# A change to a kernel

A Trainium2 kernel in Tile. Each change is traced through the code before it is run; then its result is given, and at the end why.

## The inputs

From the reference program:

~~~python
D_MODEL = 1024
BATCH = 1
SEQ = 512
DEPTH = 1
HEAD_DIM = 64
N_MOBA_HEADS = 6
N_SB_HEADS = 6
N_MEM_HEADS = 4
MOBA_WIDTH = N_MOBA_HEADS * HEAD_DIM
SB_WIDTH = N_SB_HEADS * HEAD_DIM
MEM_WIDTH = N_MEM_HEADS * HEAD_DIM
N_MEM = 256
MOBA_BLOCK = 256
MOBA_TOPK = 3
MOBA_QCHUNK = 64
SB_QBLOCK = 128
N_BUCKETS = 32
MAX_DISTANCE = 128
N_GROUPS = 4
EXPERTS_PER_GROUP = 8
N_EXPERTS = N_GROUPS * EXPERTS_PER_GROUP
EXPERT_TOPK = 2
D_EXPERT = 512
MOE_BLOCK = 256
N_BRANCH = 3
PROJ_WIDTH = 3 * MOBA_WIDTH + 3 * SB_WIDTH + MEM_WIDTH + N_BRANCH * D_MODEL
DEEPNORM_ALPHA = (2.0 * DEPTH) ** 0.25
DEEPNORM_BETA = (8.0 * DEPTH) ** -0.25
LN_EPS = 1e-5
NEG = -1e30
kernel_name = "hybrid_moba_stickbreak_memxattn_hiermoe_deepnorm"
_drawn_inputs = setup_inputs
def setup_inputs(seed: int = 0) -> dict:
    key = jax.random.key(seed)
    ks = jax.random.split(key, 20)
    f32 = jnp.float32
    L, D = DEPTH, D_MODEL
    def nrm(k, shape, scale):
        return jax.random.normal(k, shape, f32) * scale
    return {
        "x": nrm(ks[0], (BATCH, SEQ, D), 1.0),
        "mem": nrm(ks[1], (BATCH, N_MEM, D), 1.0),
        "w_in": nrm(ks[2], (L, D, PROJ_WIDTH), D ** -0.5),
        "w_mem_kv": nrm(ks[3], (L, D, 2 * MEM_WIDTH), D ** -0.5),
        "rel_bias": nrm(ks[4], (N_BUCKETS, N_MOBA_HEADS), 0.5),
        "w_br_moba": nrm(ks[5], (L, MOBA_WIDTH, D), MOBA_WIDTH ** -0.5),
        "w_br_sb": nrm(ks[6], (L, SB_WIDTH, D), SB_WIDTH ** -0.5),
        "w_br_mem": nrm(ks[7], (L, MEM_WIDTH, D), MEM_WIDTH ** -0.5),
        "w_out": nrm(ks[8], (L, D, D), D ** -0.5 * DEEPNORM_BETA),
        "ln1_g": 1.0 + nrm(ks[9], (L, D), 0.02),
        "ln1_b": nrm(ks[10], (L, D), 0.02),
        "w_router_group": nrm(ks[11], (L, D, N_GROUPS), D ** -0.5),
        "b_router_group": nrm(ks[12], (L, N_GROUPS), 0.01),
        "w_router_expert": nrm(ks[13], (L, D, N_EXPERTS), D ** -0.5),
        "b_router_expert": nrm(ks[14], (L, N_EXPERTS), 0.01),
        "w_gate": nrm(ks[15], (L, N_EXPERTS, D, D_EXPERT), D ** -0.5),
        "w_up": nrm(ks[16], (L, N_EXPERTS, D, D_EXPERT), D ** -0.5),
        "w_down": nrm(ks[17], (L, N_EXPERTS, D_EXPERT, D), D_EXPERT ** -0.5 * DEEPNORM_BETA),
        "ln2_g": 1.0 + nrm(ks[18], (L, D), 0.02),
        "ln2_b": nrm(ks[19], (L, D), 0.02),
    }
def setup_inputs(seed=0):
    import zlib
    import numpy as np
    out = dict(_drawn_inputs(seed))
    spreads = {}
    factors = {'b_router_group': 7.592, 'b_router_expert': 7.561, 'ln2_g': 2.913, 'ln2_b': 2.842}
    for name, (base, spread) in spreads.items():
        noise = np.random.default_rng([zlib.crc32(name.encode()), seed]).standard_normal(out[name].shape)
        drawn = base * np.exp(spread * noise) if base else spread * noise
        out[name] = __import__('jax').numpy.asarray(drawn.astype(out[name].dtype))
    for name, factor in factors.items():
        out[name] = (out[name] * factor).astype(out[name].dtype)
    return out
~~~

## The kernel

This version passes the check below. Parts that the changes do not touch are left out, as marked.

~~~python
import math
from contextlib import ExitStack
import numpy as np
import concourse.bass as bass
import concourse.tile as tile
from concourse import mybir
from concourse._compat import with_exitstack
from concourse.masks import make_identity
F32 = mybir.dt.float32
F32R = mybir.dt.float32r
BF16 = mybir.dt.bfloat16
I32 = mybir.dt.int32
# ... lines 13 to 16 left out
PSUM = bass.MemoryType.PSUM
DRAM = bass.MemoryType.DRAM
P = 128
S = 512
D = 1024
KT = D // P
TT = S // P
NE = 32
FE = 512
ALPHA = 2.0 ** 0.25
EPS = 1e-5
NEG = -1e30
N_EARLY = 7
WB, LOOK = 2, 1
F_M, F_A, F_B = 3.9, 3.9, 3.9
# ... lines 32 to 42 stand in the diff
OUT = ((0, 0), (0, 1), (1, 0), (1, 1), (2, 0), (3, 0), (2, 1), (3, 1))
ORDER = "G0 G1 T0 G2 L0 T1 G30 L1 R0 G31 A0 T2 L2 T3 R1 L3 R2 A1 R3 A2 A3"
@with_exitstack
def layer(ctx, tc, xT, xn, memT, w_qk, w_v, w_mk, w_mv, w_g, w_o, rb, oh, ln, wr, br,
          we, cst, out):
    nc = tc.nc
    ve, sc, pe, gp = nc.vector, nc.scalar, nc.tensor, nc.gpsimd
    def pool(name, bufs=1, space=None, side=None, waits=None):
        kw = dict(name=name, bufs=bufs)
        if waits is not None:
            kw["reuse_waits"] = waits
        if space is not None:
            kw["space"] = space
        if side is not None:
# ... lines 57 to 59 left out
    ident = cpool.tile([P, P], F32, name="ident")
    make_identity(nc, ident)
    sc.preload_act_table_set("natural_log_exp_and_others")
# ... lines 63 to 69 left out
    ps = pstk.enter_context(pool("ps1", space=PSUM))
# ... lines 71 to 75 left out
    xh = xp.tile([P, KT, S], F32R, name="xh")
    xl = xp.tile([P, KT, S], F32R, name="xl")
    yh = yp.tile([P, KT, S], F32R, name="yh")
    yl = yp.tile([P, KT, S], F32R, name="yl")
# ... lines 80 to 82 left out
    ve.tensor_copy(identb, ident)
    maskb = cpool.tile([P, P], BF16, name="maskb")
    def split(dst_h, dst_l, src, eng=None):
        if eng is ve:
            ve.tensor_copy(dst_h, src)
        else:
            sc.copy(dst_h, src)
        (gp if eng is gp else ve).tensor_tensor(out=dst_l, in0=src, in1=dst_h.bitcast(F32), op=ALU.subtract)
    def bank(tag):
        return ps.tile([P, 512], F32, name=tag, tag=tag, bufs={"pj": 3, "z": 4, "y": 1}[tag])
    def wload(src, cols=1024, keep=None, parts=1):
        raw = wp.tile([P, 1024], F32, name="wraw", tag="wraw", bufs=3)
        if keep is not None:
# ... lines 96 to 99 left out
        for i in range(parts):
            r = slice(i * cols // parts, (i + 1) * cols // parts)
            jobs.last = nc.sync.dma_start(raw[:, r], src[:, r])
            split(h[:, r], l[:, r], raw[:, r], None if keep is None else gp)
        return h, l
    def mm3(o, pairs, start=True, stop=True):
        n = len(pairs)
        for i, (lh, ll, rh, rl) in enumerate(pairs):
# ... lines 108 to 110 left out
    class Jobs:
        def __init__(self):
            self.jobs, self.pos, self.gen, self.loaded = [], 0, None, {}
        def add(self, name, src, body, cols=1024):
            self.jobs.append((name, src, cols, body))
# ... lines 116 to 118 left out
        def step(self):
            if self.pos >= len(self.jobs):
                return None
            if self.gen is None:
# ... lines 123 to 131 left out
        def fill(self, us):
            while us > 0:
                c = self.step()
                if c is None:
                    return
                us -= c
        def finish(self, name):
            last = max(i for i, j in enumerate(self.jobs) if j[0] == name)
            while self.pos <= last:
                self.step()
    jobs = Jobs()
    def proj_T(rhs_h, rhs_l, n, done):
        def body(w):
            o = bank("pj")
            for k in range(0, KT, 2):
                mm3(o[:, :n], [(w[0][:, j * P:(j + 1) * P], w[1][:, j * P:(j + 1) * P], rhs_h[:, j, :], rhs_l[:, j, :])
                               for j in (k, k + 1)], start=k == 0, stop=k == KT - 2)
# ... lines 149 to 151 left out
    def put_q(res):
        def done(o):
            for a in range(2):
                qh = ap.tile([P, S], F32R, name="qh", tag="qh", bufs=4)
                ql = ap.tile([P, S], F32R, name="ql", tag="ql", bufs=4)
                own, oth = H[a], H[1 - a]
                sc.mul(qh[own], o[own], 0.125)
                ve.scalar_tensor_tensor(out=ql[own], in0=o[own], scalar=0.125, in1=qh[own].bitcast(F32),
                                        op0=ALU.mult, op1=ALU.subtract)
                ve.tensor_copy(qh[oth], qh[own].bitcast(F32))
                ve.tensor_copy(ql[oth], ql[own].bitcast(F32))
                res.append((qh, ql))
        return done
    def put_k(res, n=S, dst=None):
        def done(o):
            for a in range(2):
                kk = ap.tile([P, S], F32R, name="kk", tag="kk", bufs=4) if dst is None else dst[a]
                sc.copy(kk[H[a], :n], o[H[a], :n])
                res.append(kk)
            for a in range(2):
                own, oth = H[a], H[1 - a]
                ve.tensor_tensor(out=res[a][oth, :n], in0=o[own, :n], in1=res[a][own, :n].bitcast(F32), op=ALU.subtract)
        return done
    def add_v(name, first, v):
        acc = {}
        def chunk(s, c):
            def body(w):
                for t in (2 * s, 2 * s + 1):
# ... lines 180 to 185 left out
                    if c == 3:
                        sc.copy(v[:, t, :], acc[t][:, :384])
# ... lines 188 to 192 left out
    def put_y(i, yps):
        sc.copy(yh[:, i, :], yps)
        ve.tensor_tensor(out=yl[:, i, :], in0=yps, in1=yh[:, i, :].bitcast(F32), op=ALU.subtract)
    last_exp = [None]
    class Soft:
        def __init__(self, q, k, v, vcol, ytile, i, bias):
            self.q, self.k, self.v, self.vcol, self.ytile, self.i, self.bias = q, k, v, vcol, ytile, i, bias
            self.w = 256 if bias is None else (i + 1) * P
        def scores(self):
# ... lines 202 to 204 left out
            for a in range(2):
# ... lines 206 to 210 left out
                src = o[:, :w]
                if self.bias is not None:
                    ve.tensor_tensor(out=s_[:, :w], in0=src, in1=self.bias[a][:, :w][:, ::-1], op=ALU.add)
                    src = s_[:, :w]
# ... lines 215 to 219 left out
        def turn(self):
            w = self.w
            self.pT = []
            for a in range(2):
                tp = bank("z")
                for j in range(w // P):
                    pe.transpose(tp[:, j * P:(j + 1) * P], self.p[a][:, j * P:(j + 1) * P], ident)
                pT = ap.tile([P, 512], F32, name="pT", tag="pT", bufs=6)
                sc.copy(pT[:, :w], tp[:, :w])
                self.pT.append(pT)
# ... lines 230 to 294 left out
    for c in range(2):
        raw = mp.tile([P, 1024], F32, name="mraw", tag="mraw", bufs=2)
        n = FIRST[c]
        for i in range(0, 4, 4 // n):
            ks, r = slice(4 * c + i, 4 * c + i + 4 // n), slice(i * 256, (i + 4 // n) * 256)
            nc.sync.dma_start(raw[:, r], memT[:, c * 1024 + i * 256:c * 1024 + (i + 4 // n) * 256])
            split(mh[:, ks, :], ml[:, ks, :], raw[:, r].rearrange("p (k t) -> p k t", t=256))
# ... lines 302 to 305 left out
    for k2 in range(4):
# ... lines 307 to 310 left out
        split(xh[:, 2 * k2:2 * k2 + 2, :], xl[:, 2 * k2:2 * k2 + 2, :], raw.rearrange("p (k t) -> p k t", t=S),
              None if k2 % 2 else gp)
    jobs.finish("mem")
# ... lines 314 to 325 left out
    def add_gate(n):
        def done(o):
            t = gpool.tile([P, S], F32, name="gt", tag="gt", bufs=N_EARLY)
            after(sc.activation(out=t, in_=o, func=AF.Sigmoid), last_exp[0])
# ... lines 330 to 344 left out
    def bias():
        ve.memset(rbt[32:33, :], 1.0)
        sc.dma_start(rbt[0:32, :], rb)
        sc.dma_start(oht, oh)
# ... lines 349 to 351 left out
        sc.dma_start(scr, vrow)
        sc.dma_start(bh[:, :, 0:256], bass.AP(scr.tensor, scr.offset, [[1, P], [384, 6], [1, 256]]))
        sc.dma_start(far, scr[:, 382:383].rearrange("h c -> c h").to_broadcast([P, 6]))
        gp.tensor_copy(bh[:, :, 256:512], far.unsqueeze(2).to_broadcast([P, 6, 256]))
# ... lines 356 to 364 left out
    jobs.finish("qm0")
    for pr in range(2):
        jobs.finish(f"qm{pr}")
# ... lines 368 to 371 left out
    for pr in range(3):
        jobs.finish(f"a{pr}")
        if pr == 0:
            jobs.finish("va")
        for i in range(TT):
            advance(Soft(qa[pr], ka[pr], va, 128 * pr, pr, i, (bh[:, 2 * pr, :], bh[:, 2 * pr + 1, :])), F_A)
    for pr in range(3):
        jobs.finish(f"b{pr}")
        if pr == 0:
            jobs.finish("vb")
# ... lines 382 to 388 left out
    x1 = x1pool.tile([P, TT, D], F32, name="x1")
    ring2 = ctx.enter_context(pool("ring2", bufs=RB, side="right", waits="tile"))
# ... lines 391 to 395 left out
    def add_branch(ct):
        def body(w):
            acc = gpool.tile([P, S], F32, name="macc", tag="macc", bufs=1)
            tmp = gpool.tile([P, S], F32, name="mtmp", tag="mtmp", bufs=1)
            for b, ks in enumerate((range(0, 3), range(3, 6), range(6, 8))):
                g = gts[3 * ct + b]
# ... lines 402 to 404 left out
                if b == 0:
                    ve.tensor_tensor(out=acc, in0=o, in1=g, op=ALU.mult)
                else:
                    ve.tensor_tensor(out=tmp, in0=o, in1=g, op=ALU.mult)
                    ve.tensor_tensor(out=acc, in0=acc, in1=tmp, op=ALU.add)
                yield 1.8
            p = mpool if ct < 6 else wo2[0]
            mg[ct] = (p.tile([P, S], F32R, name="mgh", tag="mgh", bufs=2),
                      p.tile([P, S], F32R, name="mgl", tag="mgl", bufs=2))
            split(mg[ct][0], mg[ct][1], acc)
        jobs.add(f"br{ct}", w_g[4 * ct + 3], body)
    def add_out(ct):
        def body(w):
            mh_, ml_ = mg[ct]
            for t in range(TT):
                ts = slice(t * P, (t + 1) * P)
                for c in range(2):
                    r = slice(c * 512, (c + 1) * 512)
                    o = bank("z")
                    mm3(o, [(mh_[:, ts], ml_[:, ts], w[0][:, r], w[1][:, r])])
                    if ct == 0:
                        ve.scalar_tensor_tensor(out=x1[:, t, r], in0=x1[:, t, r], scalar=ALPHA, in1=o,
                                                op0=ALU.mult, op1=ALU.add)
# ... lines 428 to 430 left out
        jobs.add(f"o{ct}", w_o[ct], body)
    g = N_EARLY
    for ct in range(6):
        while g < 3 * ct + 3:
            add_gate(g)
            g += 1
        add_branch(ct)
        if 0 < ct < 5:
            add_out(ct - 1)
# ... lines 440 to 446 left out
    def ring():
        k = nring[0] % (RA + RB + RC + RD)
        nring[0] += 1
        if k < RB:
            return ring2.tile([P, HALF], F32, name="r2", tag="r2")
        if k < RA + RB:
            return ring1.tile([P, HALF], F32, name="r1", tag="r1")
        if k < RA + RB + RC:
            return ring3.tile([P, HALF], F32, name="r3", tag="r3")
        return ring4.tile([P, HALF], F32, name="r4", tag="r4")
    def fetch(e, j, c, t=None):
        t = ring() if t is None else t
        if isinstance(e, int):
            cuts = (0, HALF // 2, HALF) if (e, j, c) == (NE - 1, 2, 1) else (0, HALF)
            for a, b in zip(cuts, cuts[1:]):
                after(nc.sync.dma_start(t[:, a:b], we[e, j, :, c * HALF + a:c * HALF + b]), lastw[0])
        else:
# ... lines 464 to 474 stand in the diff
    brt = op.tile([P, 40], F32, name="brt")
    for ct in range(6):
        jobs.finish(f"br{ct}")
        if ct == 3:
            lastw[0] = jobs.last
            for i in range(2):
                after(nc.sync.dma_start(lnb[:, i, :], ln[i:i + 1, :].to_broadcast([P, D])), lastw[0])
            after(nc.sync.dma_start(wrt, wr), lastw[0])
# ... lines 483 to 489 stand in the diff
    wo2[0] = ostk.enter_context(pool("wo2", side="right", waits="tile"))
    wo = [wload(w_o[k], keep=wo2[0]) for k in (4, 5, 6, 7)]
    jobs.finish("br7")
    lastw[0] = jobs.last
    pstk.close()
    ps = ctx.enter_context(pool("ps2", space=PSUM, waits="tile"))
    def bank3(tag):
        return ps.tile([P, 512], F32, name=tag, tag=tag, bufs={"gu": 2, "dn": 2, "xgp": 1, "ht": 1, "cb": 2}[tag])
    half = cpool.tile([P, 1], F32, name="half")
    ve.memset(half, -0.5)
    rw = op.tile([P, TT, 96], F32, name="rw")
    sm = op.tile([P, TT, 8], F32, name="sm")
    def norm(t, sm, gb, sp):
        v, x = sm[:, t, :], x1[:, t, :]
        ve.tensor_scalar(out=v[:, 2:3], in0=v[:, 0:1], scalar1=v[:, 1:2], scalar2=-1.0 / D, op0=ALU.add, op1=ALU.mult)
        sq = sp.tile([P, D], BF16, name="sq", tag="sq", bufs=1)
        sc.activation(out=sq, in_=x, func=AF.Square, bias=v[:, 2:3], accum_out=v[:, 3:4])
        ve.tensor_scalar(out=v[:, 4:5], in0=v[:, 3:4], scalar1=1.0 / D, scalar2=EPS, op0=ALU.mult, op1=ALU.add)
        gp.tensor_tensor(out=v[:, 5:6], in0=v[:, 4:5], in1=half, op=ALU.pow)
        for i in range(2):
            h = slice(i * 512, (i + 1) * 512)
            ve.scalar_tensor_tensor(out=x[:, h], in0=x[:, h], scalar=v[:, 2:3], in1=gb[:, 0, h],
                                    op0=ALU.add, op1=ALU.mult)
        for i in range(2):
            h = slice(i * 512, (i + 1) * 512)
            ve.scalar_tensor_tensor(out=x[:, h], in0=x[:, h], scalar=v[:, 5:6], in1=gb[:, 1, h],
                                    op0=ALU.mult, op1=ALU.add)
    wstk.close()
    ring1 = ctx.enter_context(pool("ring1", bufs=RA, waits="tile"))
    xbp = ctx.enter_context(pool("xb", waits="tile"))
    rpool = ctx.enter_context(pool("rout", waits="tile"))
    gpool2 = ctx.enter_context(pool("slots", waits="tile"))
    cs = rpool.tile([P, CW], F32, name="cs")
# ... lines 523 to 533 stand in the diff
    tok1, npair, lim, tile0 = cs[:, 128:132], cs[:, 132:148], cs[:, 148:180], cs[:, 180:184]
    trib = rpool.tile([P, P], BF16, name="trib")
    oneb = rpool.tile([P, P], BF16, name="oneb")
    ve.tensor_copy(trib, cs2[:, 0:128])
    ve.memset(oneb, 1.0)
    e64b = rpool.tile([P, NE], BF16, name="e64b")
    ve.tensor_copy(e64b, cs2[:, 128:160])
    gmx = rpool.tile([P, TT, 16, 3], F32, name="gmx")
    d0 = rpool.tile([P, TT, 2, 16], F32, name="d0")
    ab = rpool.tile([P, TT, NE], BF16, name="ab")
    wk = rpool.tile([P, TT, 2, 2], F32, name="wk")
    oh2 = rpool.tile([P, TT, 2, NE], F32, name="oh2")
    dst = rpool.tile([P, TT, 2], F32, name="dst")
    i32 = i128[:, 0:NE]
    def turn_x(t):
        xts = []
        for c in range(2):
            tp = bank3("gu")
            xt = op.tile([P, 4, P], F32, name="xt", tag="xt", bufs=XTB)
            for j in range(4):
                k = 4 * c + j
                pe.transpose(tp[:, j * P:(j + 1) * P], x1[:, t, k * P:(k + 1) * P], ident)
            sc.copy(xt.rearrange("p k t -> p (k t)"), tp)
            xts.append(xt)
        return xts
    def route(t, xts):
        lp = bank3("cb")[:, 0:40]
        for k in range(KT):
            pe.matmul(lp, xts[k // 4][:, k % 4, :], wrt[:, k * 40:(k + 1) * 40], start=k == 0, stop=k == KT - 1)
# ... lines 563 to 566 left out
        ve.tensor_tensor(out=lg, in0=lp, in1=brt, op=ALU.add)
        ve.max(mg, lg[:, 0:8])
        ve.max_index(ix[:, 0:8], mg, lg[:, 0:8])
        ve.tensor_scalar(out=pen, in0=i128[:, 0:4], scalar1=ix[:, 0:1], scalar2=NEG, op0=ALU.not_equal, op1=ALU.mult)
        ve.tensor_tensor(out=lm.rearrange("p (g e) -> p g e", e=8), in0=lg[:, 8:40].rearrange("p (g e) -> p g e", e=8),
                         in1=pen.unsqueeze(2).to_broadcast([P, 4, 8]), op=ALU.add)
        ve.max(m8, lm)
        ve.max_index(ix[:, 8:16], m8, lm)
        ve.tensor_scalar(out=a0, in0=i32, scalar1=ix[:, 8:9], scalar2=None, op0=ALU.is_equal)
        ve.scalar_tensor_tensor(out=ab[:, t, :], in0=i32, scalar=ix[:, 9:10], in1=a0, op0=ALU.is_equal, op1=ALU.add)
        ve.tensor_scalar(out=a1, in0=i32, scalar1=ix[:, 9:10], scalar2=None, op0=ALU.is_equal)
    def rank(t):
        w = rw[:, t, :]
        a0, a1 = oh2[:, t, 0, :], oh2[:, t, 1, :]
        cp = bank3("ht")[:, 0:NE]
# ... lines 582 to 586 left out
        ve.tensor_tensor(out=c2, in0=cp, in1=lim, op=ALU.is_gt)
        ve.scalar_tensor_tensor(out=c2, in0=c2, scalar=BIG, in1=cp, op0=ALU.mult, op1=ALU.add)
        junk = op.tile([P, NE], F32, name="junk", tag="junk", bufs=1)
        for j, a in enumerate((a0, a1)):
            ve.scalar_tensor_tensor(out=junk, in0=a, scalar=1.0, in1=c2, op0=ALU.mult, op1=ALU.mult,
                                    accum_out=dst[:, t, j:j + 1])
    last_act = [None]
    for t in range(TT):
        ve.tensor_copy(wk[:, t, :, 1], tok1[:, t:t + 1].to_broadcast([P, 2]))
        ve.tensor_copy(gmx[:, t, :, 2], tok1[:, t:t + 1].to_broadcast([P, 16]))
    def settle():
        lg, mg, m8 = rw[:, :, 0:4], rw[:, :, 72:80], rw[:, :, 80:88]
        q = op.tile([P, TT, 8], F32, name="rq")
        ve.tensor_tensor(out=q[:, :, 0:4], in0=lg, in1=mg[:, :, 0:1].to_broadcast([P, TT, 4]), op=ALU.subtract)
        ve.tensor_tensor(out=q[:, :, 4], in0=m8[:, :, 1], in1=m8[:, :, 0], op=ALU.subtract)
        last_act[0] = sc.activation(out=q[:, :, 0:5], in_=q[:, :, 0:5], func=AF.Exp)
        ve.tensor_reduce(out=q[:, :, 5], in_=q[:, :, 0:4], axis=AX.X, op=ALU.add)
        ve.scalar_tensor_tensor(out=q[:, :, 5], in0=q[:, :, 4], scalar=1.0, in1=q[:, :, 5], op0=ALU.add, op1=ALU.mult)
        ve.reciprocal(out=wk[:, :, 0, 0], in_=q[:, :, 5])
        ve.tensor_tensor(out=wk[:, :, 1, 0], in0=wk[:, :, 0, 0], in1=q[:, :, 4], op=ALU.mult)
        g2 = op.tile([P, 2 * TT, 2, NE], F32, name="g2", tag="sq", bufs=1)[:, 0:TT]
        ve.tensor_tensor(out=g2.rearrange("p t j e -> p (t j) e"), in0=oh2.rearrange("p t j e -> p (t j) e"),
                         in1=wk.rearrange("p t j c -> p (t j) c")[:, :, 0:1].to_broadcast([P, 2 * TT, NE]), op=ALU.mult)
        ve.tensor_tensor(out=gmx[:, :, :, 0:2], in0=g2[:, :, 0, :].rearrange("p t (a b) -> p t a b", b=2),
                         in1=g2[:, :, 1, :].rearrange("p t (a b) -> p t a b", b=2), op=ALU.add)
        ve.tensor_tensor(out=d0.rearrange("p t j a -> p (t j) a"),
                         in0=dst.rearrange("p t j -> p (t j)").unsqueeze(2).to_broadcast([P, 2 * TT, 16]),
                         in1=npair.unsqueeze(1).to_broadcast([P, 2 * TT, 16]), op=ALU.add)
    class Pair:
        def __init__(self, p):
            self.p, self.y_h, self.y_l = p, [None, None], [None, None]
        def start(self):
            if self.p < 2:
                self.sel = gpool2.tile([P, TT, P], F32, name="sel", tag="sel", bufs=2)
            else:
                self.sel = gpool2.tile([P, 2 * TT, P], BF16, name="sel", tag="sel", bufs=2)[:, 0:TT, :]
            self.xg = gpool2.tile([P, KT, P], F32, name="xg", tag="xg", bufs=2)
        def select(self, t, d=None):
            if d is None:
# ... lines 626 to 630 left out
        def gather(self, c, bank="xgp"):
            o = bank3(bank)
            for j in range(4):
                k = 4 * c + j
                if self.p < 2:
                    srcs = [(x1[:, t, k * P:(k + 1) * P], self.sel[:, t, :]) for t in range(TT)]
                else:
                    srcs = [(xb[0][:, i, t, k * P:(k + 1) * P], self.sel[:, t, :]) for t in range(TT) for i in range(3)]
                for i, (a, b) in enumerate(srcs):
                    pe.matmul(o[:, j * P:(j + 1) * P], a, b, start=i == 0, stop=i == len(srcs) - 1)
            sc.copy(self.xg[:, 4 * c:4 * c + 4, :], o.rearrange("p (k t) -> p k t", t=P))
        def info(self):
            sp = bank3("ht")
            for t in range(TT):
                if self.p < 2:
                    pe.matmul(sp[:, 0:3], self.sel[:, t, :], gmx[:, t, self.p, :], start=t == 0, stop=t == TT - 1)
                else:
                    for i in range(3):
                        pe.matmul(sp[:, 0:3], self.sel[:, t, :], gmb[0][:, i, t, self.p, :], start=t + i == 0,
# ... lines 650 to 657 stand in the diff
            spot = self.si[0:n, 4:8]
            ve.tensor_tensor(out=spot, in0=self.si[0:n, 2:3].to_broadcast([n, TT]), in1=tile0[0:n], op=ALU.subtract)
            ve.tensor_tensor(out=self.sT[0:n].rearrange("p (t i) -> p t i", i=P), op=ALU.is_equal,
                             in0=spot.unsqueeze(2).to_broadcast([n, TT, P]),
                             in1=i128[0:n].unsqueeze(1).to_broadcast([n, TT, P]))
        def room(self, c, dt=F32R):
# ... lines 664 to 675 stand in the diff
                    o = bank3(banks[c])
                    r = slice(c * 512, (c + 1) * 512)
                    sT = self.sT[0:n, t * P:(t + 1) * P]
                    if self.y_h[c] is None:
                        pe.matmul(o, sT.bitcast(F32), self.y_l[c][0:n], start=True, stop=True)
                    else:
                        pe.matmul(o, sT, self.y_h[c][0:n], start=True, stop=False)
                        pe.matmul(o, sT, self.y_l[c][0:n], start=False, stop=True)
                    if sums is None:
                        ve.tensor_tensor(out=x1[:, t, r], in0=x1[:, t, r], in1=o, op=ALU.add)
                    else:
                        ve.scalar_tensor_tensor(out=x1[:, t, r], in0=x1[:, t, r], scalar=1.0, in1=o, op0=ALU.mult,
                                                op1=ALU.add, accum_out=sums[:, t, c:c + 1])
    xb = [None]
    def split3(c):
        r = slice(c * 512, (c + 1) * 512)
        for t in range(TT):
            d = late[0].tile([P, 512], F32, name="r3", tag=("sT", "sq")[t % 2], bufs=1)
            b = [xb[0][:, i, t, r] for i in range(3)]
            sc.copy(b[0], x1[:, t, r])
            ve.tensor_tensor(out=d, in0=x1[:, t, r], in1=b[0], op=ALU.subtract)
            sc.copy(b[1], d)
            ve.tensor_tensor(out=b[2], in0=d, in1=b[1], op=ALU.subtract)
    def split_gates():
        gmb[0] = g = late[0].tile([P, 3, TT, 16, 3], BF16, name="gmb")
        f = lambda a: a.rearrange("p t a c -> p (t a c)")
        r = late[0].tile([P, TT * 48], F32, name="gr", tag="sq", bufs=1)
        ve.tensor_copy(f(g[:, 0]), f(gmx))
        ve.tensor_tensor(out=r, in0=f(gmx), in1=f(g[:, 0]), op=ALU.subtract)
        ve.tensor_copy(f(g[:, 1]), r)
        ve.tensor_tensor(out=f(g[:, 2]), in0=r, in1=f(g[:, 1]), op=ALU.subtract)
    late, gmb = [None], [None]
    pairs = [Pair(p) for p in range(16)]
    pairs[0].start()
    first = []
    def project(t, cols=(0, 1)):
        ts = slice(t * P, (t + 1) * P)
        os_ = [bank3("dn") for c in cols]
        for ks in (range(3), range(3, 4)):
            for c, o in zip(cols, os_):
                r = slice(c * 512, (c + 1) * 512)
                mm3(o, [(mg[4 + k][0][:, ts], mg[4 + k][1][:, ts], wo[k][0][:, r], wo[k][1][:, r]) for k in ks],
                    start=ks[0] == 0, stop=ks[0] == 3)
        for c, o in zip(cols, os_):
            r = slice(c * 512, (c + 1) * 512)
            ve.scalar_tensor_tensor(out=x1[:, t, r], in0=x1[:, t, r], scalar=1.0, in1=o, op0=ALU.mult, op1=ALU.add,
# ... lines 722 to 724 left out
    def gather0(t):
        for k in range(KT):
            pe.matmul(first[k // 4][:, k % 4 * P:k % 4 * P + P], x1[:, t, k * P:(k + 1) * P], pairs[0].sel[:, t, :],
                      start=t == 0 and k % 4 == 0, stop=t == TT - 1, skip_group_check=True)
    def place(t):
        rank(t)
        pairs[0].select(t, (dst[:, t, 0:1], dst[:, t, 1:2]))
    with tc.manual_schedule(engines={mybir.EngineType.PE}):
        xt_ = {}
        for step in ORDER.split():
            t = int(step[1])
            if step[0] == "G":
                project(t, (0, 1) if len(step) == 2 else (int(step[2]),))
                if t == 0:
                    first += [bank3("xgp"), bank3("cb")]
            elif step[0] == "T":
                xt_[t] = turn_x(t)
            elif step[0] == "L":
                route(t, xt_[t])
            elif step[0] == "R":
# ... lines 745 to 748 left out
    for c in range(2):
        sc.copy(pairs[0].xg[:, 4 * c:4 * c + 4, :], first[c].rearrange("p (k t) -> p k t", t=P))
    over = []
    def overflow_table():
        ov = late[0].tile([P, 8, NE], F32, name="ov", tag="ov", bufs=1)
        ove = late[0].tile([1, 20], F32, name="ove")
        ovi = late[0].tile([1, 20], I32, name="ovi")
        dv = late[0].tile([P, TT, 2], F32, name="dv")
        over.extend((ovi, dv))
        ovt = late[0].tile([1, 16, NE], F32, name="ovt", tag="sT", bufs=1)
        cp = bank3("ht")[:, 0:NE]
        for t in range(TT):
            pe.matmul(cp, oneb, ab[:, t, :], start=t == 0, stop=t == TT - 1)
        cnt, nb, inc, exc = (ov[:, i, :] for i in range(4))
        ve.tensor_copy(cnt, cp)
        ve.tensor_scalar(out=nb, in0=cnt, scalar1=64.5, scalar2=None, op0=ALU.is_gt)
        for j in range(2, 8):
            ve.scalar_tensor_tensor(out=nb, in0=cnt, scalar=64.0 * j + 0.5, in1=nb, op0=ALU.is_gt, op1=ALU.add)
        ve.memset(ov[:, 4, :], 1.0)
        ve.tensor_tensor_scan(out=inc, data0=ov[:, 4, :], data1=nb, initial=0.0, op0=ALU.mult, op1=ALU.add)
        ve.tensor_tensor(out=exc, in0=inc, in1=nb, op=ALU.subtract)
        ve.tensor_tensor(out=ovt, in0=ov[0:1, 2:3, :].to_broadcast([1, 16, NE]),
                         in1=i128[0:1, 0:16].unsqueeze(2).to_broadcast([1, 16, NE]), op=ALU.is_le)
        ve.tensor_reduce(out=ove[:, 0:16], in_=ovt, axis=AX.X, op=ALU.add)
        ve.tensor_scalar(out=ove[:, 0:16], in0=ove[:, 0:16], scalar1=float(NE - 1), scalar2=None, op0=ALU.min)
        ve.tensor_copy(ove[:, 16:17], ov[0:1, 2, NE - 1:NE])
        ve.tensor_copy(ovi[:, 0:17], ove[:, 0:17])
        hi, low, base, rf = ov[:, 5, 0:8], ov[:, 5, 8:16], ov[:, 5, 16:24], ov[:, 5, 24:32]
        for t in range(TT):
            for j in range(2):
                ve.scalar_tensor_tensor(out=ov[:, 6, :], in0=oh2[:, t, j, :], scalar=1.0, in1=lim,
                                        op0=ALU.mult, op1=ALU.mult, accum_out=ov[:, 5, 16 + 2 * t + j:17 + 2 * t + j])
        ve.tensor_tensor(out=rf, in0=dst.rearrange("p a b -> p (a b)"), in1=base, op=ALU.subtract)
        ve.tensor_scalar(out=hi, in0=rf, scalar1=0.5 * BIG, scalar2=-BIG, op0=ALU.is_gt, op1=ALU.mult)
        ve.scalar_tensor_tensor(out=rf, in0=rf, scalar=63.5, in1=hi, op0=ALU.add, op1=ALU.add)
        ve.tensor_scalar(out=hi, in0=rf, scalar1=63.5, scalar2=None, op0=ALU.is_gt)
        for j in range(2, 8):
            ve.scalar_tensor_tensor(out=hi, in0=rf, scalar=64.0 * j - 0.5, in1=hi, op0=ALU.is_gt, op1=ALU.add)
        for t in range(TT):
            for j in range(2):
                ve.scalar_tensor_tensor(out=ov[:, 6, :], in0=oh2[:, t, j, :], scalar=1.0, in1=exc,
                                        op0=ALU.mult, op1=ALU.mult, accum_out=ov[:, 5, 16 + 2 * t + j:17 + 2 * t + j])
        ve.tensor_scalar(out=low, in0=base, scalar1=64.0, scalar2=-64.0, op0=ALU.mult, op1=ALU.add)
        ve.tensor_tensor(out=low, in0=low, in1=rf, op=ALU.add)
        ve.tensor_scalar(out=hi, in0=hi, scalar1=0.5, scalar2=-8192.0, op0=ALU.is_lt, op1=ALU.mult)
        ve.tensor_tensor(out=dv.rearrange("p a b -> p (a b)"), in0=low, in1=hi, op=ALU.add)
    ostk.close()
    ring3 = ctx.enter_context(pool("ring3", bufs=RC, waits="tile"))
    ep = ctx.enter_context(pool("ep", side="right", waits="tile"))
    ring4 = ctx.enter_context(pool("ring4", bufs=RD, side="right", waits="tile"))
# ... lines 799 to 812 stand in the diff
        ve.tensor_tensor(out=dst[a], in0=src[a], in1=lo[a], op=ALU.add)
        return dst
    def colmm(o, n, lhs, rhs):
        for k in range(n):
# ... lines 817 to 929 stand in the diff
            pairs[15].combine((t,), (c,), sm2, (("cb", "cb", "xgp", "ht")[t], ("gu", "gu", "cb", "cb")[t]))
            sq = late[0].tile([P, 512], BF16, name="sq2", tag="sq", bufs=1)
            sc.activation(out=sq, in_=x1[:, t, r], func=AF.Square, bias=v[:, 0:1], scale=-0.5 * D,
                          accum_out=v[:, 3 + c:4 + c])
    def last_norm(gb):
        def inner(t, halves=(0, 1)):
            for i in halves:
                h = slice(i * 512, (i + 1) * 512)
                ve.scalar_tensor_tensor(out=x1[:, t, h], in0=x1[:, t, h], scalar=sm2[:, t, 5:6], in1=gb[:, 0, h],
                                        op0=ALU.add, op1=ALU.mult)
        def outer(t, halves=(0, 1)):
            for i in halves:
                h = slice(i * 512, (i + 1) * 512)
                x, rs = x1[:, t, h], sm2[:, t, 7:8]
                if (t, i) in SHARED:
                    sc.mul(x, x, rs)
                    gp.tensor_tensor(out=x, in0=x, in1=gb[:, 1, h], op=ALU.add)
                else:
                    ve.scalar_tensor_tensor(out=x, in0=x, scalar=rs, in1=gb[:, 1, h], op0=ALU.mult, op1=ALU.add)
        def variance():
            v = [sm2[:, :, i] for i in range(8)]
            ve.scalar_tensor_tensor(out=v[3], in0=v[3], scalar=EPS * D ** 3 / 4.0, in1=v[4], op0=ALU.add, op1=ALU.add)
            ve.scalar_tensor_tensor(out=v[3], in0=v[3], scalar=4.0 / D ** 3, in1=v[6], op0=ALU.mult, op1=ALU.subtract)
            gp.tensor_tensor(out=v[7], in0=v[3], in1=half.to_broadcast([P, TT]), op=ALU.pow)
        m, d = sm2[:, :, 5], sm2[:, :, 6]
        ve.tensor_tensor(out=m, in0=sm2[:, :, 0], in1=sm2[:, :, 1], op=ALU.add)
        ve.tensor_scalar(out=m, in0=m, scalar1=-1.0 / D, scalar2=None, op0=ALU.mult)
        ve.scalar_tensor_tensor(out=d, in0=sm2[:, :, 0], scalar=2.0 / D, in1=m, op0=ALU.mult, op1=ALU.add)
        ve.tensor_tensor(out=d, in0=d, in1=d, op=ALU.mult)
# ... lines 959 to 964 left out
        outer(0, (1,))
        outer(1)
        inner(2)
        outer(2)
        inner(3)
        outer(3)
        for t, i in OUT:
            h = slice(i * 512, (i + 1) * 512)
            nc.sync.dma_start(out[t * P:(t + 1) * P, h], x1[:, t, h])
    def choose(p):
# ... lines 975 to 990 stand in the diff
        e = nc.sync.value_load(ovi[0:1, bass.ds(i, 1)], min_val=0, max_val=NE - 1)
        pair = Pair(0)
        sel = gpool2.tile([P, 2, TT, 64], F32, name="sel_o", tag="sel", bufs=2)
        selb = gpool2.tile([P, 4 * TT, 64], BF16, name="selb_o", tag="sel", bufs=2)[:, 0:TT, :]
        for t in range(TT):
            for j in range(2):
                ve.tensor_scalar(out=sel[:, j, t, :], in0=i128[:, 0:64], scalar1=dv[:, t, j:j + 1], scalar2=None,
                                 op0=ALU.is_equal)
        ve.tensor_tensor(out=selb, in0=sel[:, 0], in1=sel[:, 1], op=ALU.add)
        ve.tensor_scalar(out=dv, in0=dv, scalar1=-64.0, scalar2=None, op0=ALU.add)
        sp = bank3("ht")
        for t in range(TT):
            for j in range(2):
                pe.matmul(sp[0:64, 0:2], sel[:, j, t, :], wk[:, t, j, :], start=t + j == 0, stop=t + j == TT)
        pair.si = ep.tile([P, 8], F32, name="si", tag="si", bufs=3)
        ve.tensor_copy(pair.si[0:64, 0:1], sp[0:64, 0:1])
        ve.tensor_copy(pair.si[0:64, 2:3], sp[0:64, 1:2])
        pair.xg = gpool2.tile([P, KT, P], F32, name="xg", tag="xg", bufs=2)
        o = bank3("xgp")
        for k in range(KT):
            for t in range(TT):
                for j in range(3):
# ... lines 1013 to 1031 stand in the diff
        last_sums(1)
        last_norm(lnb2[0])
_ORDER = ["xT", "xn", "memT", "w_qk", "w_v", "w_mk", "w_mv", "w_g", "w_o", "rb", "oh", "ln", "wr", "br", "we", "cst"]
def layout(inputs):
    f=np.float32
    g=lambda n: np.asarray(inputs[n])
    x=g("x")[0]; mem=g("mem")[0]; w=g("w_in")[0]; wk=g("w_mem_kv")[0]
    def kp(a):
        return a.reshape(8,128,-1).transpose(1,0,2)
    c=np.ascontiguousarray
    qk=[]
# ... lines 1043 to 1046 left out
    d["xT"]=c(kp(x.T.copy()).reshape(128,4096))
    d["xn"]=c(x)
    d["memT"]=c(kp(mem.T.copy()).reshape(128,2048))
# ... lines 1050 to 1058 left out
    gs=[]
    for ct in range(8):
        for b in range(3): gs.append(kp(w[:,2560+1024*b+128*ct:2560+1024*b+128*ct+128]).reshape(128,1024))
        gs.append(kp(wbr[:,128*ct:128*ct+128]).reshape(128,1024))
    d["w_g"]=c(np.stack(gs))
# ... lines 1064 to 1072 left out
    d["ln"]=c(np.stack([g("ln1_g")[0],g("ln1_b")[0],g("ln2_g")[0],g("ln2_b")[0]]))
# ... lines 1074 to 1094 left out
def kernel(**inputs):
# ... lines 1096 to 1102 left out
    for name in _ORDER:
        a = laid[name]
        arrays[f"in_{name}_dram"] = a
        args.append(nc.dram_tensor(f"in_{name}_dram", a.shape, _mybir.dt.from_np(a.dtype), kind="ExternalInput").ap())
    args.append(nc.dram_tensor("out_0_dram", (S, D), F32, kind="ExternalOutput").ap())
# ... lines 1108 to 1110 left out
    return r.results[0]["out_0_dram"].reshape(1, S, D)
~~~

## The check

Each version is built for the chip and then run in the instruction-level simulator with its race detector on. The run must end, and the outputs must be finite and agree with the reference within bounds. A version can fail by a data race, a semaphore race, a deadlock, NaN or inf, wrong values, a read of memory that it has not written, or a refusal by the build. The simulator fills memory that was never written with NaN and refuses most reads of bytes that still belong to an earlier tile. Tile gives a tile its slot at its first write; tiles of one tag take their slots in the order in which the code first writes them, while other ready work may be reordered; a deadlock over slots is found when the kernel is built. The race detector takes semaphore waits and drains, with what follows from them, as order. Queue order serves between TensorE's matmuls and transposes, except in the row-tile case below; on another engine it does not order a compute instruction's write after an earlier compute instruction's read, whatever the distance. It also counts as data races, when nothing orders them, two engines on one PSUM bank and 32-partition quadrant, reads included; two matmuls from different row tiles of one tiling mode into one bank and quadrant; and two Pool instructions in which different Q7 cores both read or both write the same 16 partitions, the cores being counted from each operand's start partition. A wait on an engine's compute instruction covers its earlier compute instructions. Most reads of SBUF or PSUM bytes last written under another tensor's name are refused, padding included.

## Change 1, to the kernel above

~~~diff
--- before.py
+++ after.py
@@ -32,11 +32,10 @@
 H = (slice(0, 64), slice(64, 128))
 RA, RB, RC, RD = 6, 4, 4, 2
 HALF = 2048
-AHEAD = (10, 11, 2, 20, 21)
+MIDP = 8
 CW = 184
 BIG = 8192.0
 SHARED = ((1, 0), (1, 1), (2, 0), (2, 1))
-MID = 17
 XTB = 2
 HTB = 1
 FIRST = (2, 1)
@@ -464,11 +463,20 @@
             nc.sync.dma_start(t, we[bass.ds(e, 1), j].rearrange("o p f -> p (o f)")[:, c * HALF:(c + 1) * HALF])
         return t
     pieces = {}
-    def prefetch(e, j, cs=(0, 1), ts=(None, None)):
-        for c, t in zip(cs, ts):
-            pieces[e, j, c] = fetch(e, j, c, t)
     def weights(e, j, c):
-        return pieces.pop((e, j, c)) if isinstance(e, int) and (e, j, c) in pieces else fetch(e, j, c)
+        if (e, j, c) not in pieces:
+            ahead(1)
+        return pieces.pop((e, j, c))
+    def pieces_of(p):
+        return [(e, j, c) for j in range(3) for c in range(2) for e in (2 * p, 2 * p + 1)]
+    todo = [x for p in range(16) for x in pieces_of(p)]
+    todo[4:15] = todo[4:6] + todo[8:15] + todo[6:8]
+    taken = [0]
+    def ahead(n, ts=()):
+        for i in range(n):
+            e, j, c = todo[taken[0]]
+            taken[0] += 1
+            pieces[e, j, c] = fetch(e, j, c, ts[i] if i < len(ts) else None)
     lnb = op.tile([P, 2, D], F32, name="lnb")
     wrt = op.tile([P, KT * 40], F32, name="wrt")
     cs2 = op.tile([P, 160], F32, name="cs2")
@@ -483,7 +491,7 @@
             after(nc.sync.dma_start(brt, br.to_broadcast([P, 40])), lastw[0])
         if ct in (2, 4):
             lastw[0] = jobs.last
-            prefetch(ct // 2 - 1, 0)
+            ahead(2)
     jobs.finish("g23")
     jobs.load(len(jobs.jobs) - 1)
     xstk.close()
@@ -523,11 +531,8 @@
     nc.sync.dma_start(cs, cst[:, 0:CW])
     nc.sync.dma_start(cs2, cst[:, CW:CW + 160])
     t = xbp.tile([P, 3 * HALF], F32, name="xb", tag="xb")
-    prefetch(1, 1, ts=(t[:, 0:HALF], t[:, HALF:2 * HALF]))
-    prefetch(0, 2, ts=(t[:, 2 * HALF:], None))
-    prefetch(1, 2)
-    prefetch(2, 0)
-    prefetch(2, 1, (0,))
+    ahead(3, [t[:, i * HALF:(i + 1) * HALF] for i in range(3)])
+    ahead(RA)
     i128 = cs[:, 0:128]
     i128b = rpool.tile([P, P], BF16, name="i128b")
     ve.tensor_copy(i128b, i128)
@@ -650,8 +655,7 @@
                                   stop=t + i == TT + 1)
             si = ep.tile([P, 8], F32, name="si", tag="si", bufs=3)
             ve.tensor_copy(si[:, 0:3], sp[:, 0:3])
-            ve.tensor_copy(si[0:64, 3:4], sp[64:128, 1:2])
-            self.gate = (si[0:64, 0:1], si[0:64, 3:4])
+            ve.tensor_copy(si[H[1], 0:1], sp[H[1], 1:2])
             self.si = si
         def places(self, n=P):
             self.sT = late[0].tile([P, S], F32R, name="sT", tag="sT", bufs=1)
@@ -664,12 +668,11 @@
             if dt is F32R:
                 self.y_h[c] = late[0].tile([P, 512], F32R, name=f"y_h{c}", tag=f"y_h{c}", bufs=1)
             self.y_l[c] = late[0].tile([P, 512], dt, name=f"y_l{c}", tag=f"y_l{c}", bufs=1)
-        def finish(self, c, q, o, inplace=False):
+        def finish(self, c, o):
             if self.y_h[c] is None:
-                fold(self.y_l[c], o, q)
+                sc.copy(self.y_l[c], o)
             else:
-                y = fold(None if inplace else ep.tile([P, 512], F32, name="yo", tag="g", bufs=1), o, q)
-                split(self.y_h[c][H[q]], self.y_l[c][H[q]], y[H[q]])
+                split(self.y_h[c], self.y_l[c], o)
         def combine(self, ts, cs=(0, 1), sums=None, banks=("cb", "cb"), n=P):
             for t in ts:
                 for c in cs:
@@ -799,14 +802,11 @@
     once = ExitStack()
     oncep = once.enter_context(pool("once", side="right", waits="tile"))
     t = oncep.tile([P, 2 * HALF], F32, name="once")
-    prefetch(0, 1, ts=(t[:, 0:HALF], t[:, HALF:]))
-    prefetch(2, 1, (1,))
-    prefetch(3, 0)
-    prefetch(3, 1)
-    prefetch(2, 2, (0,))
+    ahead(2, [t[:, 0:HALF], t[:, HALF:]])
+    ahead(RC + RD)
     after(sc.preload_act_table(AF.Silu), last_act[0])
-    def fold(dst, src, q=0):
-        a, b = H[q], H[1 - q]
+    def fold(dst, src):
+        a, b = H
         lo = ep.tile([P, 512], F32, name="lo", tag="lo", bufs=1)
         sc.copy(lo[a], src[b])
         dst = lo if dst is None else dst
@@ -817,113 +817,75 @@
             pe.matmul(o[H[k % 2]], lhs(k), rhs(k), start=k < 2, stop=k >= n - 2)
     def row(tag, dt=F32):
         return ep.tile([64, 512], dt, name=tag, tag=tag, bufs=1)
-    def up(e, q, pair, j, t):
-        w = [weights(e, j, c) for c in range(2)]
+    def up(p, j):
         o = bank3("gu")
-        colmm(o, KT, lambda k: pair.xg[:, k, H[q]], lambda k: w[k // 4][:, k % 4 * 512:k % 4 * 512 + 512])
-        fold(t, o)
-        return t
-    def hidden(g, u, gate):
-        sc.activation(out=g, in_=g, func=AF.Silu)
-        ve.scalar_tensor_tensor(out=u, in0=u, scalar=gate, in1=g, op0=ALU.mult, op1=ALU.mult)
-    def turn(u):
+        for k in range(KT):
+            for q in range(2):
+                if k % 4 == 0:
+                    w = held[q] = weights(2 * p + q, j, k // 4)
+                pe.matmul(o[H[q]], pairs[p].xg[:, k, H[q]], held[q][:, k % 4 * 512:k % 4 * 512 + 512],
+                          start=k == 0, stop=k == KT - 1)
+        return o
+    def hidden(p, g, u):
+        gs = ep.tile([P, 512], F32, name="g", tag="g", bufs=1)
+        hs = ep.tile([P, 512], F32, name="u", tag="u", bufs=1)
+        sc.activation(out=gs, in_=g, func=AF.Silu)
+        ve.scalar_tensor_tensor(out=hs, in0=u, scalar=pairs[p].si[:, 0:1], in1=gs, op0=ALU.mult, op1=ALU.mult)
+        return hs
+    def turn(u, n=P):
         hp = bank3("ht")
         for k in range(4):
-            pe.transpose(hp[:, k * 64:(k + 1) * 64], u[:, k * P:(k + 1) * P], ident[0:64, 0:64])
-        hT = late[0].tile([P, 4, 64], F32, name="hT", tag="hT", bufs=2)
-        sc.copy(hT.rearrange("p a b -> p (a b)"), hp[:, 0:256])
+            pe.transpose(hp[:, k * n:(k + 1) * n], u[:, k * P:(k + 1) * P], ident[0:n, 0:n])
+        hT = late[0].tile([P, 4, P], F32, name="hT", tag="hT", bufs=1)
+        sc.copy(hT[:, :, 0:n], hp[:, 0:4 * n].rearrange("p (k t) -> p k t", t=n))
         return hT
-    def product(e, hT, c):
-        w = weights(e, 2, c)
+    def down(p, hT, c):
+        pair = pairs[p]
+        pair.room(c, F32 if p == 15 and c == 1 else F32R)
         o = bank3("dn")
-        colmm(o, 4, lambda k: hT[:, k, :], lambda k: w[:, k * 512:(k + 1) * 512])
-        return o
-    def down(e, hT, c):
-        pair, q = pairs[e // 2], e % 2
-        if q == 0:
-            pair.room(c, F32 if e == NE - 2 and c == 1 else F32R)
-        pair.finish(c, q, product(e, hT, c))
+        w = [weights(2 * p + q, 2, c) for q in range(2)]
+        for k in range(4):
+            for q in range(2):
+                pe.matmul(o[H[q]], hT[:, k, H[q]], w[q][:, k * 512:(k + 1) * 512], start=k == 0, stop=k == 3)
+        pair.finish(c, o)
     sm2 = rpool.tile([P, TT, 8], F32, name="sm2")
-    def spread(t, c):
-        r = slice(c * 512, (c + 1) * 512)
-        o = bank3("xgp")
-        pe.matmul(o, ones[0], t[0][0:1, r], start=True, stop=True)
-        sc.copy(t[1][:, r], o)
-    held, lnb2, ones = [None], [], [None]
-    def expert(e):
-        p, q = divmod(e, 2)
-        prev = held[0]
-        g = up(e, q, pairs[p], 0, row("g"))
-        if prev is not None:
-            hT = turn(prev)
-        if e == NE - 2:
-            lnt = (ring(), ring())
-            nc.sync.dma_start(lnt[0][0:1, :], ln[2:4, :].rearrange("(o a) b -> o (a b)", o=1))
-            lnb2.append(lnt[1].rearrange("p (a b) -> p a b", b=D))
-            ones[0] = late[0].tile([1, P], F32, name="ones", tag="ov", bufs=1)
-            ve.memset(ones[0], 1.0)
-            spread(lnt, 0)
-        if q == 0 and 0 < p < 15:
-            pairs[p + 1].gather(0)
-        elif q == 1 and p > 0:
+    held, lnb2 = [None, None], []
+    def pair_step(p):
+        g = up(p, 0)
+        if p > 0:
             pairs[p - 1].combine((0,))
             pairs[p - 1].combine((1,), banks=("xgp", "ht"))
-        u = up(e, q, pairs[p], 1, row("u"))
-        hidden(g, u, pairs[p].gate[q])
-        held[0] = u
-        if e == NE - 2:
-            spread(lnt, 1)
-        for c in range(2):
-            if q == 1 and p > 0 and c == 0:
-                pairs[p - 1].combine((2,))
-                pairs[p - 1].combine((3,), banks=("xgp", "ht"))
-            if prev is not None:
-                if e == 1 and c == 1:
-                    hT1 = turn(u)
-                down(e - 1, hT, c)
-                if e == NE - 2:
-                    spread(lnt, 2 + c)
-        if q == 0 and p > 0:
-            pairs[p - 1].places()
-        if e == 1:
-            for c in range(2):
-                down(1, hT1, c)
-            held[0] = None
-            pairs[1].gather(0)
-            pairs[1].gather(1, "cb")
-            pairs[1].info()
-        elif q == 0 and 0 < p < 15:
-            pairs[p + 1].gather(1)
-            pairs[p + 1].info()
-        if e == 0:
+        u = up(p, 1)
+        hs = hidden(p, g, u)
+        if p == 0:
             once.close()
             late[0] = ctx.enter_context(pool("late", side="right", waits="tile"))
             split_gates()
-        if e == 1:
+        else:
+            pairs[p - 1].combine((2,))
+            pairs[p - 1].combine((3,), banks=("xgp", "ht"))
+        if p < 15:
+            pairs[p + 1].gather(0)
+        hT = turn(hs)
+        if p < 15:
+            pairs[p + 1].gather(1, "cb" if p == 0 else "xgp")
+            pairs[p + 1].info()
+        pairs[p].places()
+        for c in range(2):
+            down(p, hT, c)
+        if p == 0:
             xb[0] = xbp.tile([P, 3, TT, D], BF16, name="xb", tag="xb")
             split3(0)
             split3(1)
             for t in range(TT):
                 sc.mul(x1[:, t, :], x1[:, t, :], ALPHA)
-        if e == 3:
+        if p == 1:
             overflow_table()
-    def last_expert():
-        e = NE - 1
-        g = up(e, 1, pairs[15], 0, row("g"))
-        hT = turn(held[0])
-        pairs[14].combine((0,))
-        pairs[14].combine((1,), banks=("xgp", "ht"))
-        u = up(e, 1, pairs[15], 1, row("u"))
-        hidden(g, u, pairs[15].gate[1])
-        pairs[14].combine((2,))
-        pairs[14].combine((3,), banks=("xgp", "cb"))
-        down(e - 1, hT, 0)
-        hT1 = turn(u)
-        down(e - 1, hT, 1)
-        hT = hT1
-        pairs[15].places()
-        down(e, hT, 0)
-        down(e, hT, 1)
+        if p == 15:
+            lnt = ring().rearrange("p (a b) -> p a b", b=D)
+            lnb2.append(lnt)
+            for i in range(2):
+                nc.sync.dma_start(lnt[:, i, :], ln[2 + i:3 + i, :].to_broadcast([P, D]))
     def last_sums(c):
         for t in range(TT):
             v, r = sm2[:, t, :], slice(c * 512, (c + 1) * 512)
@@ -975,16 +937,15 @@
         pairs[p].start()
         for t in range(TT):
             pairs[p].select(t)
-    def experts(es):
-        for e in es:
-            if e % 2 == 0 and e // 2 + 1 < 16:
-                choose(e // 2 + 1)
-            expert(e)
+    def steps(ps):
+        for p in ps:
+            if p + 1 < 16:
+                choose(p + 1)
+            pair_step(p)
     with tc.manual_schedule(engines={mybir.EngineType.PE}):
         pairs[0].info()
-        experts(range(MID + 1))
-    for h in AHEAD:
-        prefetch(MID + h // 10, h % 10)
+        steps(range(MIDP + 1))
+    ahead(RA + RB + RC + RD - 2)
     ovi, dv = over
     nov = nc.values_load(ovi[0:1, 16:17], min_val=0, max_val=16)
     with tc.For_i(0, nov, 1) as i:
@@ -1013,19 +974,29 @@
                     pe.matmul(o[:, k * 64:(k + 1) * 64], xb[0][:, j, t, k * P:(k + 1) * P], selb[:, t, :],
                               start=t + j == 0, stop=t + j == TT + 1)
         sc.copy(pair.xg[:, :, 0:64], o.rearrange("p (k t) -> p k t", t=64))
-        g = up(e, 0, pair, 0, row("g"))
-        u = up(e, 0, pair, 1, late[0].tile([64, 512], F32, name="uo", tag="sq", bufs=1))
-        hidden(g, u, pair.si[0:64, 0:1])
-        hT = turn(u)
+        room = [ring(), ring()]
+        def up1(j, t):
+            w = [fetch(e, j, c, room[c]) for c in range(2)]
+            o = bank3("gu")
+            colmm(o, KT, lambda k: pair.xg[:, k, 0:64], lambda k: w[k // 4][:, k % 4 * 512:k % 4 * 512 + 512])
+            return fold(t, o)
+        g = up1(0, row("g"))
+        u = up1(1, late[0].tile([64, 512], F32, name="uo", tag="sq", bufs=1))
+        sc.activation(out=g, in_=g, func=AF.Silu)
+        ve.scalar_tensor_tensor(out=u, in0=u, scalar=pair.si[0:64, 0:1], in1=g, op0=ALU.mult, op1=ALU.mult)
+        hT = turn(u, 64)
         pair.places(64)
         for c in range(2):
+            w = fetch(e, 2, c, room[c])
+            o = bank3("dn")
+            colmm(o, 4, lambda k: hT[:, k, 0:64], lambda k: w[:, k * 512:(k + 1) * 512])
+            y = fold(None, o)
             pair.y_h[c] = ep.tile([P, 512], F32R, name="y_ho", tag="g", bufs=1)
             pair.y_l[c] = late[0].tile([P, 512], F32R, name="y_lo", tag="sq", bufs=1)
-            pair.finish(c, 0, product(e, hT, c), True)
+            split(pair.y_h[c][0:64], pair.y_l[c][0:64], y[0:64])
             pair.combine(range(TT), (c,), n=64)
     with tc.manual_schedule(engines={mybir.EngineType.PE}):
-        experts(range(MID + 1, NE - 1))
-        last_expert()
+        steps(range(MIDP + 1, 16))
     with tc.manual_schedule(engines={mybir.EngineType.PE, mybir.EngineType.DVE, mybir.EngineType.Activation, mybir.EngineType.Pool,
                                      mybir.EngineType.SP}):
         last_sums(0)
~~~

### Trace

1. The hunks in order.
   - Constants: `AHEAD` and `MID` go, `MIDP = 8` comes.
   - Fetching: `prefetch` becomes a list `todo` with cursor `taken` and `ahead(n, ts)`. It touches ring2, ring1, ring3, ring4 and the `xb` and `once` tiles.
   - `info`: the second expert's gate stays on partitions 64-127, in `si[H[1], 0:1]`.
   - `finish`: no fold; the whole `o` is split or copied.
   - `up`, `hidden`, `turn`, `down`: both experts of a pair share one bank, in partition halves. `hT` becomes `[P,4,P]` with bufs 1.
   - `pair_step` replaces `expert` and `last_expert`. `places` moves ahead of `down` and belongs to pair p; `split3`, the `ALPHA` scaling and `overflow_table` follow it.
   - `lnt` is now one ring tile loaded by two broadcast DMAs.
   - The overflow loop has its own `room`, `up1` and fetches.

2. Is the `todo` splice consistent? Pair 0 gives indices 0-11 and pair 1 starts at 12. The slice 4:15 holds 11 entries and the replacement has 2+7+2 = 11. The order becomes 0-3, then (0,1,0), (1,1,0), (0,2,0), (1,2,0), (0,2,1), (1,2,1), (2,0,0), (3,0,0), (2,0,1), (0,1,1), (1,1,1), then (3,0,1) and on. It is a permutation, so no piece is lost.

3. Where do the pieces land?
   - Two `ahead(2)` calls fill ring2's 4 slots with indices 0-3.
   - `ahead(3, ...)` puts (0,1,0), (1,1,0), (0,2,0) in the `xb` tile.
   - `ahead(RA)` puts six in ring1, nring 4 to 9.
   - The `once` tile takes (0,1,1) and (1,1,1), both read in `up(0, 1)` before `once.close()`.
   - `ahead(RC + RD)` puts six in ring3 and ring4, so `taken` is 21 and nring is 16.

   The `xb` tile's last weight read is `down(0, hT, 0)`, before the new `xb[0]` is written. These uses close.

4. Does on-demand fetching find the right piece? Pair 1 uses indices 12-23. Through 20 they exist; (3,2,0) is index 21, and `ahead(1)` fetches exactly that. After step 8, 9*12 = 108 pieces are taken, 103 of them through the ring. `ahead(14)` takes 14 of 16 slots and the loop's two `ring()` calls take the other two. Slots agree.

5. Is a shared `gu` bank legal? `o[H[0]]` covers quadrants 0 and 1, and `o[H[1]]` covers 2 and 3. Each half has its own `start=k == 0`. The Trainium skill's PSUM page states that `first_mm` clears bits only over the bank and the quadrants written, so the halves do not clear each other. Both matmuls contract over 128 rows, hence one row tile.

6. Operands of `hidden`: `u` in PSUM, `si[:, 0:1]` and `gs` in SBUF, so only one tensor input comes from PSUM. The gate is written over partitions 0-127 by `si[:, 0:3]`, then H[1] is overwritten from `sp[H[1], 1:2]`, same partitions. `si[:, 2:3]`, which `places` reads, is untouched. `turn` writes 4*128 = 512 columns, one bank, with a 128x128 identity. `hT` occupies 2048 bytes as before. In `split(y_h, y_l, o)`, both engines read PSUM and write SBUF. All legal.

7. The `late` pool's tags come next, since `places` moved. The line is `self.sT = late[0].tile([P, S], F32R, name="sT", tag="sT", bufs=1)`. In `pair_step(0)`, `pairs[p].places()` writes pair 0's sT. Its readers are the matmuls of `pairs[p - 1].combine(...)`, which run in `pair_step(1)`, so the slot is held until `combine((3,))` of step 1 has issued and finished.

8. Who else takes tag "sT"? `split3(0)`, called at the end of `pair_step(0)`, after `places`: `d = late[0].tile([P, 512], F32, name="r3", tag=("sT", "sq")[t % 2], bufs=1)`. For t = 0 this is tag "sT". Tiles of one tag are first written in code order, so `d` comes after pair 0's sT and needs its only slot. In the old code `places` for pair 0 ran at e == 2, after the `split3` at e == 1.

9. Can pair 0's sT be released without `split3`? The chain in step 1:
   - `combine((0,))` writes two "cb" banks (bufs 2), then `ve.tensor_tensor(out=x1[:, t, r], in0=x1[:, t, r], in1=o, op=ALU.add)` for t = 0.
   - That add follows `sc.mul(x1[:, t, :], x1[:, t, :], ALPHA)` on the same bytes.
   - The mul must follow `ve.tensor_tensor(out=d, in0=x1[:, t, r], in1=b[0], op=ALU.subtract)` of `split3`, which reads the unscaled x1.
   - That subtract writes `d`, which waits for the "sT" slot.

   So neither add for t = 0 can run and both "cb" banks stay held.

10. Does the PE reach the last reader anyway? `combine((1,))` uses "xgp" and "ht", one buffer each; its adds wait likewise, since x1[:, 1] is also scaled after `split3`. Then `combine((2,))` asks for a third "cb" bank, whose slot is released only by an add of t = 0. PE is in a manual schedule, so its order is fixed, and no matmul of t = 2 or 3 can run. Those matmuls read sT, so sT is never released. The cycle closes: `d` -> sT release -> `combine` t = 2, 3 -> "cb" slot -> add t = 0 -> mul -> `d`. Reordering on VectorE or ScalarE cannot break it, as every edge is data or slot.

11. The same shape in `overflow_table`: `ovt` with tag "sT" after pair 1's `places`. Its slot waits for pair 1's combines in step 2, which do not need `ovt`; other VectorE work may go ahead. That place alone would not close a cycle.

12. The rest, briefly. `lnt` is 2*1024 floats, equal to `HALF`, and both DMAs fill it. In the loop, `turn(u, 64)` writes `hT[:, :, 0:64]` and only that part is read. `places(64)` keeps its form.

13. Weighing: the fetch order, shared banks and gate move stand up. The "sT" slot cycle between `places` of pair 0, `split3` and the `ALPHA` scaling holds on every schedule and is met when the slots are assigned. The expected outcome is a slot deadlock found at build time.

Verdict before the run: it deadlocks (chance of passing: 4 in 100).

### Result

The version deadlocked.

~~~text
DeadlockException: Deadlock detected!
Tile sel_4923 (needed by I-4925, InstTensorScalarPtr from kernel.py::633) is waiting for a slot of tag 'sel' (without tag= or offset=, a tile's tag is its name) of pool 'slots' (bufs=2); all of that tag's slots are held by sel_4373, sel_4667.
Tile r3_4329 (needed by I-4331, InstTensorTensor from kernel.py::699) is waiting for a slot of tag 'sT' of pool 'late' (bufs=1); all of that tag's slots are held by sT_4299.
Tile cb_4437 (needed by I-4438, InstMatmult from kernel.py::685) is waiting for a slot of tag 'cb' (without tag= or offset=, a tile's tag is its name) of pool 'ps2' (bufs=2); all of that tag's slots are held by cb_4400, cb_4404.
Tile r4_4934 (needed by I-4935, InstDMACopy from kernel.py::461) is waiting for a slot of tag 'r4' (without tag= or offset=, a tile's tag is its name) of pool 'ring4' (bufs=2); all of that tag's slots are held by r4_4176, r4_4911.
Tile r2_4937 (needed by I-4938, InstDMACopy from kernel.py::461) is waiting for a slot of tag 'r2' (without tag= or offset=, a tile's tag is its name) of pool 'ring2' (bufs=4); all of that tag's slots are held by r2_4582, r2_4597, r2_4599, r2_4678.
Tile r1_4978 (needed by I-4979, InstDMACopy from kernel.py::461) is waiting for a slot of tag 'r1' (without tag= or offset=, a tile's tag is its name) of pool 'ring1' (bufs=6); all of that tag's slots are held by r1_4681, r1_4690, r1_4693, r1_4719, r1_4722, r1_4731.
Tile r3_5167 (needed by I-5168, InstDMACopy from kernel.py::461) is waiting for a slot of tag 'r3' (without tag= or offset=, a tile's tag is its name) of pool 'ring3' (bufs=4); all of that tag's slots are held by r3_4734, r3_4892, r3_4894, r3_4909.
If the tiles on a line above must be live at the same time, raise bufs= for their tag or give some of them another tag.
  line 1079, in kernel: with _tile.TileContext(nc) as tc:
~~~

## Trying a fix

Steps 7 to 10 found this: r3_4329 waits for 'sT' held by sT_4299, and cb_4437 for the banks cb_4400 and cb_4404. The early `pairs[p].places()` also carries pair 8's sT across the overflow loop, where `pair.places(64)` needs that one slot; placing just before `combine` cures both.

~~~diff
--- before.py
+++ after.py
@@ -854,4 +854,5 @@
         g = up(p, 0)
         if p > 0:
+            pairs[p - 1].places()
             pairs[p - 1].combine((0,))
             pairs[p - 1].combine((1,), banks=("xgp", "ht"))
@@ -871,5 +872,6 @@
             pairs[p + 1].gather(1, "cb" if p == 0 else "xgp")
             pairs[p + 1].info()
-        pairs[p].places()
+        if p == 15:
+            pairs[p].places()
         for c in range(2):
             down(p, hT, c)
~~~

Now `split3` takes 'sT' before pair 0, `ovt` follows pair 0's combines, and the loop's sT comes before pair 8's, so no holder waits on a later writer. Pair 15 still gets its sT before `last_sums`. The longer life of `si` is the new cost: pair 8, pair 9 and the loop fill exactly its three slots. A second fault in the new shared banks or loop remains possible, but their counts close, so a pass is likely. Chance of passing: 80 in 100.

The patched version passed the check.

The run confirms that the patched version builds and passes in the simulator; it was not run on a chip. The patch cures the fault. It gives up writing a pair's `sT` in its own step, except for pair 15. Neither hunk was run alone, and no run showed the loop conflict by itself. The code suggests `bufs=2` on every tile of tag `sT` instead, if the left-out pool sizes leave room; no run tried it.

## Why change 1 failed

The rule comes from the code and the message: the one slot of tag `sT`, given at the first write in code order, is freed only after its tile's last reader, so no tile that those readers depend on may queue behind it.

Before the change, pair 0's `places` ran at `e == 2`, after `split3`, and pair 8's ran at `e == 18`, after the overflow loop.

On a chip. The build stops while the instructions are being ordered, so no program exists and nothing reaches a chip.

The trace in hindsight. The trace's verdict was right. Steps 8 to 10 decided it.

Step 10's "its adds wait likewise, since x1[:, 1] is also scaled after `split3`" is false: for t = 1 `d` takes tag `sq`, not `sT`, so that scaling does not depend on the blocked slot. Of the adds and scalings, the cycle needs only those of t = 0, and the message lists no `sq` wait.

Step 12 let `places(64)` go with "keeps its form" and missed a second conflict, which no run showed alone: pair 8's `sT` would be held across the loop until `pair_step(9)`. Step 11's claim that `ovt` alone would not close a cycle is not settled by the runs; in the patched version `overflow_table` comes before pair 1's `places`.

Step 4's "Pair 1 uses indices 12-23" is false: after the splice pair 1 sits at 10-12 and 15-23, and 13 and 14 hold (0,1,1) and (1,1,1). Its conclusion stands, since (3,2,0) is still index 21.

To carry over. When a change moves the first write or a reader of a tile, list the tiles of the same tag that are first written between that write and the last reader, loops included. Check whether any of them must wait because all the tag's slots are held, and whether a reader of a holder depends on it by data, by another slot or by a fixed engine order.
